# A change to a kernel

A Trainium2 kernel in raw Bass. Each change is traced through the code before it is run; then its result is given, and at the end why.

## The inputs

From the reference program:

~~~python
D_MODEL = 2048
BATCH = 1
SEQ = 256
DEPTH = 1
MIX_WIDTH = D_MODEL
RWKV_WIDTH = MIX_WIDTH // 2
RWKV_HEAD = 64
RWKV_HEADS = RWKV_WIDTH // RWKV_HEAD
DECAY_LORA = 64
AAA_LORA = 64
GATE_LORA = 160
RWKV_LN_EPS = 64e-5
ATT_WIDTH = MIX_WIDTH - RWKV_WIDTH
ATT_HEAD = 128
ATT_HEADS = ATT_WIDTH // ATT_HEAD
ATT_KV_HEADS = 2
IDX_HEADS = 16
IDX_HEAD = 64
TOPK_MAX = 256
Q_BLOCK = 128
ROPE_THETA = 500000.0
N_MEM = 256
CROSS_HEADS = 4
CROSS_HEAD = 128
D_FF = 4 * D_MODEL
NORM_EPS = 1e-5
RWKV_SPLITS = (RWKV_WIDTH, RWKV_WIDTH, RWKV_WIDTH, DECAY_LORA, AAA_LORA, GATE_LORA)
ATT_SPLITS = (ATT_WIDTH, ATT_KV_HEADS * ATT_HEAD, ATT_KV_HEADS * ATT_HEAD,
              IDX_HEADS * IDX_HEAD, IDX_HEAD, IDX_HEADS)
RWKV_COLS = sum(RWKV_SPLITS)
ATT_COLS = sum(ATT_SPLITS)
IN_COLS = RWKV_COLS + ATT_COLS
GRID_W = 64
CTX_LEN = 256
N_MIXERS = 3
N_MOD = 6
EPS = 1e-6
NEG_INF = -1e30
D_FF_2 = 5632
FFN_CONV = 3
CHUNK = 128
A_WIDTH = 2 * D_MODEL
A_GROUPS = 16
NA_HEADS = 16
def setup_inputs(seed=0):
    out = dict(first_inputs(seed))
    for name, value in second_inputs(seed + 1).items():
        if name != "x":
            out[name + "_2"] = value
    return out
def setup_inputs(seed=0):
    import zlib
    import numpy as np
    out = dict(_drawn_inputs(seed))
    spreads = {}
    factors = {'a0': 3.11,
     'k_k': 3.615,
     'lnx_w': 5.928,
     'lnx_b': 6.297,
     'norm_cross': 8.0,
     'norm_mem': 8.0,
     'norm_mlp': 7.546,
     'ffn_conv_b_2': 5.219}
    for name, (base, spread) in spreads.items():
        noise = np.random.default_rng([zlib.crc32(name.encode()), seed]).standard_normal(out[name].shape)
        drawn = base * np.exp(spread * noise) if base else spread * noise
        out[name] = jnp.asarray(drawn.astype(out[name].dtype))
    for name, factor in factors.items():
        out[name] = (out[name] * factor).astype(out[name].dtype)
    return out
~~~

## The kernel

This version passes the check below. Parts that the changes do not touch are left out, as marked.

~~~python
from contextlib import ExitStack
import numpy as np
import concourse.bass as bass
from concourse import mybir
F32 = mybir.dt.float32
F32R = mybir.dt.float32r
I32 = mybir.dt.int32
U8 = mybir.dt.uint8
ALU = mybir.AluOpType
ACT = mybir.ActivationFunctionType
AX_X = mybir.AxisListType.X
P = 128
T = 256
# ... lines 14 to 16 left out
RWT = RW // P
CH = 64
# ... lines 19 to 32 left out
COL = {}
_n = 0
for _name, _w in [("spare", 24), ("norm_mix", DC), ("norm_cross", DC), ("norm_mem", DC), ("norm_mlp", DC), ("norm_final", DC),
                  ("norm_g0", DC), ("norm_g1", DC), ("final_g", DC), ("c", DC), ("ada_b", 96), ("g_v", AWC),
                  ("conv", FF2C * 8), ("mu", 27), ("w0", RWT), ("a0", RWT), ("k_k", RWT), ("k_a", RWT),
                  ("r_k", RWT), ("lnx_w", RWT), ("lnx_b", RWT), ("inv_freq", 2), ("i64", CH),
# ... lines 39 to 43 left out
T_LORA, T_QI, T_Q, T_KA, T_VA, T_K, T_R, T_V = 0, 3, 11, 19, 21, 23, 31, 39
# ... lines 45 to 48 left out
TW = T + 1
# ... lines 50 to 57 left out
    def wait(self, eng, g, i, name):
        eng.wait_ge(self.sems[g], len(self.names) * i + self.order(i).index(name) + 1)
    def done(self, ins, g, name):
        i, k = divmod(self.next[g], len(self.names))
        assert self.order(i)[k] == name, (self.order(i)[k], name)
        self.next[g] += 1
        ins.then_inc(self.sems[g], 1)
def make_mixers(nc, at, sem, A, K, e):
    proj, par, col, one, ps, ident, act_in = (e[x] for x in "proj par col one ps ident act_in".split())
# ... lines 67 to 72 left out
    OS = O2 + 11 * K + 640
# ... lines 74 to 82 left out
    e1 = sets("e1", [P, 4, CH + 1], 7 * K, (O3 + 6 * K + 512, OS + 3 * K))
    rk = sets("rk", [P, 8], 7 * K + 1088, (e["O_HL"] + 9 * K + 768, e["O_HL"] + 9 * K + 800))
    W = 9 * K
    OP = OR + 36 * K
# ... lines 87 to 95 left out
    kq = temps("kq", [P, T], O2 + K, 4 * K, OP + 7 * K, W)
    bp = temps("bp", [P, T], O2 + 2 * K, 4 * K, OP + 8 * K, W)
    e2 = temps("e2", [P, T], O2 + 3 * K, 4 * K, OR + 34 * K, K)
    OC = OP + 18 * K
# ... lines 100 to 104 left out
    mt = lane("mt", [P, 2, CH], OC + 24 * K, K)
    st = lane("st", [P, 2, CH], OC + 24 * K + 512, K)
    pa = lane("pa", [P, 2, 2, P], O2, 2 * K)
    nn = lane("nn", [P, 3, CH], O2 + 4 * K, 768)
    r2 = lane("r2", [P, T], O2 + 5 * K + 512, K)
    y1 = lane("y1", [P, T], O2 + 7 * K + 512, K)
    yq = lane("yq", [P, T], O2 + 9 * K + 512, K)
    rv = lane("rv", [P, 8], O2 + 11 * K + 512, 32)
    mk = at("mk", [P, 9, P], O3)
    blk = at("blk", [P, 2, P], O3 + 4 * K + 512)
    m_tri = mk[:, 0:1, :].to_broadcast([P, 4, P])
    m_start = mk[:, 7:9, :].rearrange("p a b -> p (a b)")
    i64 = par[:, COL["i64"]:COL["i64"] + CH]
    omka = par[:, COL["spare"] + 16:COL["spare"] + 16 + RWT]
    OW = e["O_ACT"] + 16 * K
    tab = at("tab", [P, 4, T], OW)
    tp = at("tp", [P, 3, T], OW + 4 * K)
    posi = at("posi", [P, T], OW + 7 * K, I32)
    kd = at("kd", [P, 2, T], OW + 8 * K)
    rel = lane("rel", [P, 2, 384], OW + 10 * K, 3 * K)
    ki2 = at("ki2", [P, T], OA)
    sc = at("sc", [P, 384], OA + K)
    wk = at("wk", [P, 384], OA + 2 * K + 512)
    rt = lane("rt", [P, 2, T], OA + 4 * K, 2 * K)
    bias = at("bias", [P, 384], e["O_HL"] + 8 * K)
    wi = at("wi", [P, 2, 16], e["O_HL"] + 9 * K + 512)
    m8 = at("m8", [P, 2, 8], e["O_HL"] + 9 * K + 640)
    dead = lambda t: e["O_P"] + (t * TW * 4 + 31) // 32 * 32
    sm = [at(f"sm{j}", [P, 384], dead((T_K, T_R)[j // 4]) + 1536 * (j % 4)) for j in range(8)]
    pt = [at(f"pt{j}", [P, 3, P], dead(T_V) + 1536 * j) for j in range(2)]
    sx_ = at("sx_", [P, 8, 4], dead(T_V) + 3 * K)
    def steps(name, names, later=None):
        return Steps([sem(f"{name}{g}") for g in lanes], names, later)
    PD = steps("prep_d", "km kv kk cs k2 bp bo at b0 bk rt", "km kv cs k2 bp kk bo at b0 bk rt")
    PA = steps("prep_a", "kq gg root sg aa am e1 e2 ta tb tc", "kq root sg aa gg am e1 e2 ta tb tc")
    PT = steps("prep_t", "kn wa g rb bs tr")
    CD = steps("core_d", "l0 l1 x0 t0 x1 z1 x2 z2 x3 z3 x4 z4 x5 r2 mt1 mt2 n0 n1 n2 s2 s3")
    CA = steps("core_a", "ey zw c1 c2 c3 c4 c5 ac y1")
    CT = steps("core_t", "ll ln w p1 q1 p2 q2 p3 q3 p4 q4 p5 q5 au ry mn s1 s2 yy")
    YD = steps("tail_d", "yd ve vi yn yo yg lo")
    YA = steps("tail_a", "yq vr hi")
    YT = steps("tail_t", "va vb")
    lw_in, lw2_in, mk_in, pos_in = sem("lw_in"), sem("lw2_in"), sem("mk_in"), sem("pos_in")
    swapped, kd_in, rt_zero = [sem(f"swapped{g}") for g in range(4)], sem("kd_in"), sem("rt_zero")
    SWAPPED = {}
    for g, names in enumerate((("r2", "q0", "q2", "k0"), ("r3", "q1", "q3"), ("r0",), ("r1",))):
        n = 0
        for name in names:
            n += 64 if name[0] == "r" else 32
            SWAPPED[name] = (g, n)
    pre_d, pre_a, tab_p = sem("pre_d"), sem("pre_a"), sem("tab_p")
    scored = lambda *js: "".join(f"a{j}{hd}{b} " for j in js for hd in range(2) for b in range(2))
    ID = Steps([sem("index_d")], "tb1 r0u r0t r0q r1u r1t r1q ki1 ki2 ki3 wi z r2u r2t r2q " + scored(0) + "r3u r3t r3q " +
               scored(1, 2) + "tb0 q0u q0t q0q " + scored(3) + "q1u q1t q1q " + scored(4, 5) + "q2u q2t q2q " + scored(6) +
               "q3u q3t q3q " + scored(7) + "k0u k0t k0q")
    IA = Steps([sem("index_a")], "s2 s3 s0 s1 rl0 rl1 rl2 rl3 rl4 rl5 rl6 rl7 vt")
    IT = Steps([sem("index_t")], "wt h0 h1 h2 h3 h4 h5 h6 h7 vt")
    JD = Steps([sem("sel_d")], "cp " + " ".join(f"m{r}{b} r{r}{b}" for r in range(8) for b in range(2)) + " eq bi")
    JP = Steps([sem("sel_p")], "c0 c1 d0 d1")
    softmax = lambda k: f"sm{k} ma{k} mb{k} ng{k} "
    top = lambda k: f"ma{k} mb{k} ng{k} "
    HD = Steps([sem("att_d")], "".join(softmax(k) for k in range(4)) + "sm4 sm5 " + top(4) + top(5) + "rc0 rc1 rc2 rc3 rc4 rc5 sm6 " +
               top(6) + softmax(7) + "rc6 lo0 rc7 " + " ".join(f"lo{k}" for k in range(1, 8)))
    HA = Steps([sem("att_a")], "".join(f"ea{k} eb{k} " for k in range(6)) + "pc0 pc1 ea6 eb6 h0 pc2 ea7 eb7 h1 " +
               "".join(f"pc{k + 1} h{k} " for k in range(2, 7)) + "h7")
    HT = Steps([sem("att_t")], "s0 s1 s2 s4 s3 s5 s6 pt0 s7 pt1 o0 " + "".join(f"pt{k + 1} o{k} " for k in range(1, 7)) + "o7")
    HP = Steps([sem("att_p")], " ".join(f"na{k} nb{k}" for k in range(8)))
    RWKV_ALL = len(YD.names) * 4
    def sync(sp):
        for g in lanes:
            CD.wait(sp, g, 3, "r2")
    def loads(act):
        act.dma_start(blk[:, :, :], A["const"][:, C_BLK1:C_BLK1 + 2, :]).then_inc(mk_in, 16)
# ... lines 178 to 185 left out
    tiles = lambda n: (proj[:, T_R + n, 1:TW], proj[:, T_K + n, 1:TW], proj[:, T_V + n, 1:TW])
    chunks = lambda x: x.rearrange("p (c t) -> p c t", t=CH)
    swap = lambda x: x.rearrange("p (b c t) -> p c b t", b=2, c=2)
# ... lines 189 to 207 left out
    def gpsimd(pool, sum_squares):
# ... lines 209 to 220 left out
        pool.dma_start(posi[:, :], A["pos"].to_broadcast([P, T])).then_inc(pos_in, 16)
# ... lines 222 to 243 left out
        swap_halves("r2", T_QI + 4, "r0q")
# ... lines 245 to 254 left out
        for b, (src, pre) in enumerate(((sc, "c"), (bias, "d"))):
# ... lines 256 to 261 left out
        for k in range(8):
            HD.wait(pool, 0, 0, f"rc{k}")
            for b, name in enumerate("ab"):
                v = sm[k][:, 0:P] if b == 0 else sm[k][:, P:384]
                HP.done(pool.tensor_scalar(v, v, sx_[:, k, 2 + b:3 + b], None, ALU.mult), 0, f"n{name}{k}")
    BANKS = [dict(kn=lambda g: 2 * g, wa=lambda g: 2 * g + 1, g=lambda g: 2 * g, rb=lambda g: 4 + 2 * g, bs=lambda g: 2 * g,
                  tr=lambda g: 2 * g, tv=lambda g: 2 * g + 1),
             dict(kn=lambda g: 4 * g + 2, wa=lambda g: 4 * g + 3, g=lambda g: 4 * g + 2, rb=lambda g: 4 * g + 2,
                  bs=lambda g: 4 * g + 3, tr=lambda g: 4 * g + 2, tv=lambda g: 4 * g + 3)]
    def bank(i, g, what):
        return ps[:, BANKS[i > 0][what](g), :]
    def spread_bank(i, g):
        return ps[:, 4 * g + (3 if i < 3 else 2), 0:T]
    def sums_of(i, g):
        return bank(i, g, "kn")[:, 0:4]
    def squares_k_a(act, i):
        for g in lanes:
            n = 2 * i + g
            if i:
                PT.wait(act, g, i - 1, "kn")
            PA.done(act.activation(kq[i][g][:, :], tiles(n)[1], ACT.Square, scale=col("k_k", n)), g, "kq")
    def gate_a(act, i):
        for g in lanes:
            PT.wait(act, g, i, "g")
# ... lines 286 to 291 left out
    def sigmoids_a(act, i):
        for g in lanes:
            n = 2 * i + g
            PT.wait(act, g, i, "wa")
# ... lines 296 to 303 left out
    def decays_a(act, i):
        for g in lanes:
            q = 2 * (i % 2) + g
            PD.wait(act, g, i, "cs")
            PA.done(act.activation(e1[q][:, :, 1:CH + 1], chunks(cs[i][g][:, :]), ACT.Exp, scale=-C_HALF), g, "e1")
            PA.done(act.activation(e2[i][g][:, :], cs[i][g][:, :], ACT.Exp, scale=C_HALF), g, "e2")
    def turned_a(act, i):
        for g in lanes:
            PT.wait(act, g, i, "tr")
# ... lines 313 to 315 left out
            PA.done(act.activation(tm[i][g][:, 1:3, :, :], bank(i, g, "tv").rearrange("p (a b c) -> p a b c", a=2, b=2),
# ... lines 317 to 321 left out
    def packed(x, lv):
        return x.rearrange("p (a n b) -> p a n b", a=4, b=1 << lv)
    def scalar(act, split_first):
        act.wait_ge(pre_d, 2)
        act.dma_start(lwa1[:, 0:2, :, :], A["lora"][2:4].rearrange("n p b c -> p n b c")).then_inc(lw_in, 16)
        act.dma_start(lwa1[:, 2:6, :, :], A["lora"][4:8].rearrange("n p b c -> p n b c")).then_inc(lw2_in, 16)
        def unit(i):
            for g in lanes:
                CA.done(act.activation(xx[g][:, :, :, :].rearrange("p a b c -> p (a b) c"),
                                       i64.unsqueeze(1).to_broadcast([P, 8, CH]), ACT.Copy), g, "ey")
        def applied_v(i):
            for g in lanes:
                CT.wait(act, g, i, "w")
                CA.done(act.activation(aw[i][g][:, :, :, CH:P], ps[:, 4 * g + 2, 0:T].rearrange("p (h b f) -> p h b f", h=2, b=2),
                                       ACT.Copy), g, "zw")
        def product(i, lv):
            for g in lanes:
                CT.wait(act, g, i, f"p{lv}")
                CA.done(act.activation(half(pp[g][:, :, :], lv, 0), packed(ps[:, 4 * g, 0:P], lv), ACT.Copy), g, f"c{lv}")
        def applied(i):
            for g in lanes:
                CT.wait(act, g, i, "au")
                CA.done(act.activation(pa[g][:, :, :, :], ps[:, 4 * g, :].rearrange("p (a b c) -> p a b c", a=2, b=2),
                                       ACT.Copy), g, "ac")
            if i == 3:
                exponentials(4)
            for g in lanes:
                CD.wait(act, g, i, "r2")
                CA.done(act.activation(swap(y1[g][:, :]), ps[:, 4 * g + 1:4 * g + 3, P:T].rearrange("p c (b t) -> p c b t", b=2),
                                       ACT.Copy), g, "y1")
        def variance(i):
            for g in lanes:
                YD.wait(act, g, i, "yd")
                YA.done(act.activation(yq[g][:, :], y1[g][:, :], ACT.Square), g, "yq")
            if i == 3:
                turned_copy(0)
                turned_copy(1)
            for g in lanes:
                YD.wait(act, g, i, "ve")
                YA.done(act.activation(rv[g][:, 0:4], rv[g][:, 0:4], ACT.Sqrt), g, "vr")
        def high(i):
            for g in lanes:
                for z in lanes:
                    YD.wait(act, z, i, "yg")
                YA.done(act.activation(act_in[:, 2 * i + g, 0:T], yq[g][:, :], ACT.Copy), g, "hi")
        def exponentials(k):
            HD.wait(act, 0, 0, f"ng{k}")
            for b in range(2):
                v = sm[k][:, 0:P] if b == 0 else sm[k][:, P:384]
                HA.done(act.activation(v, v, ACT.Exp, bias=sx_[:, k, b:b + 1], accum_out=sx_[:, k, 2 + b:3 + b]),
                        0, f"e{'ab'[b]}{k}")
        def turned_copy(k):
            HT.wait(act, 0, 0, f"pt{k}")
            if k >= 2:
                HT.wait(act, 0, 0, f"o{k - 2}")
            HA.done(act.activation(pt[k % 2][:, :, :], ps[:, 4 * (k % 2) + 1, 0:384].rearrange("p (a b) -> p a b", a=3),
                                   ACT.Copy), 0, f"pc{k}")
# ... lines 379 to 479 left out
    def index_vector(dve, n):
        def d(name, ins, chain=False):
# ... lines 482 to 484 left out
        def rope(name, tile, cosine):
            x = proj[:, tile:tile + 2, 1:TW]
            g, landed = SWAPPED[name]
            table = lambda q: tab[:, q:q + 1, :].to_broadcast([P, 2, T])
# ... lines 489 to 492 left out
        def scaled_tables(k):
            d(f"tb{k}", dve.tensor_tensor(tab[:, 2 * k:2 * k + 2, :], tab[:, 2 * k:2 * k + 2, :],
                                          e["rmix"][:, :].unsqueeze(1).to_broadcast([P, 2, T]), ALU.mult), True)
# ... lines 496 to 502 left out
        if n == 30:
            IA.wait(dve, 0, 0, "s3")
# ... lines 505 to 520 left out
        for at_n, name, tile, table in ((38, "r2", T_QI + 4, 2), (40, "r3", T_QI + 6, 2), (46, "q0", T_Q, 0),
# ... lines 522 to 535 left out
        if n == 72:
            dve.wait_ge(mk_in, 32)
            dve.tensor_scalar(omka, col("k_a", 0, RWT), -1.0, 1.0, ALU.mult, ALU.add).then_inc(pre_d, 1)
            for q in range(2):
                ins = dve.memset(e1[q][:, :, 0:1], 1.0)
# ... lines 541 to 558 left out
        def jd(name, ins, chain=False):
# ... lines 560 to 577 left out
    def index_tensor(pe, g, s):
# ... lines 579 to 587 left out
        if (g, s) == (3, 5):
            evacuated(3)
            pe.wait_ge(pre_a, 3)
            for b in range(2):
                ins = pe.transpose(ps[:, 3, b * P:(b + 1) * P], proj[:, T_KI, 1 + b * P:1 + (b + 1) * P], ident[:, :])
# ... lines 593 to 623 left out
        if (g, s) == (7, 3):
            evacuated(7)
            for v in range(2):
                for b in range(2):
                    ins = pe.transpose(ps[:, 1, (2 * v + b) * P:(2 * v + b + 1) * P],
                                       proj[:, T_VA + v, 1 + b * P:1 + (b + 1) * P], ident[:, :])
# ... lines 630 to 654 left out
    def pd(dve, i, g, name, ins, chain=False):
# ... lines 656 to 658 left out
    def norm_k_d(dve, i):
        for g in lanes:
            PT.wait(dve, g, i, "kn")
            if i == 0:
                PA.wait(dve, g, i, "gg")
            pd(dve, i, g, "km", dve.tensor_scalar(rk[2 * (i % 2) + g][:, 0:4], sums_of(i, g), 1e-24, None, ALU.max))
# ... lines 665 to 669 left out
    def key_d(dve, i):
        for g in lanes:
            n = 2 * i + g
            PT.wait(dve, g, i, "rb")
            pd(dve, i, g, "kk", dve.scalar_tensor_tensor(kk[i][g][:, :], tiles(n)[1], col("k_k", n), bank(i, g, "rb")[:, 0:T],
# ... lines 675 to 679 left out
    def bonus_d(dve, i):
        for g in lanes:
            n = 2 * i + g
            PA.wait(dve, g, i, "am")
            pd(dve, i, g, "k2", dve.tensor_tensor(tb[i][g][:, 1, :], tiles(n)[1], am[i][g][:, :], ALU.mult), True)
            pd(dve, i, g, "bp", dve.scalar_tensor_tensor(bp[i][g][:, :], tiles(n)[0], col("r_k", n), tb[i][g][:, 1, :],
                                                    ALU.mult, ALU.mult))
    def bonus_v_d(dve, i):
        for g in lanes:
            PT.wait(dve, g, i, "bs")
            pd(dve, i, g, "bo", dve.tensor_tensor(bo[2 * (i % 2) + g][:, :], bank(i, g, "bs")[:, 0:T], tiles(2 * i + g)[2], ALU.mult))
    def decayed_d(dve, i, which=lanes):
        for g in which:
            q = 2 * (i % 2) + g
            PA.wait(dve, g, i, "e2")
            for c in range(2):
                ins = dve.scalar_tensor_tensor(chunks(ar[q][:, 0, :])[:, 1 - c:4:2, :], chunks(kk[i][g][:, :])[:, c:4:2, :], -1.0,
                                               e1[q][:, c:4:2, 0:CH], ALU.mult, ALU.mult)
            pd(dve, i, g, "at", ins)
            pd(dve, i, g, "b0", dve.tensor_tensor(tb[i][g][:, 0, :], kk[i][g][:, :], aa[i][g][:, :], ALU.mult))
    def grown_d(dve, i, which=lanes):
        for g in which:
            q = 2 * (i % 2) + g
            PD.wait(dve, g, i, "b0")
            pd(dve, i, g, "bk", dve.tensor_tensor(bk[q][:, :, :], tb[i][g][:, :, :], e2[i][g][:, :].unsqueeze(1).to_broadcast([P, 2, T]),
                                             ALU.mult))
            pd(dve, i, g, "rt", dve.tensor_tensor(chunks(ar[q][:, 1, :]), chunks(tiles(2 * i + g)[0]), e1[q][:, :, 1:CH + 1],
                                             ALU.mult))
    def vector(dve, split_first):
        for q in (2, 3):
            ins = dve.memset(e1[q][:, :, 0:1], 1.0)
# ... lines 711 to 713 left out
        def cd(i, g, name, ins, chain=False):
            CD.done(ins, g, name)
            if chain:
                CD.wait(dve, g, i, name)
        level = lambda lv, w: half_of(mk[:, lv + 1, w * CH:(w + 1) * CH].bitcast(I32), lv, w).unsqueeze(1)
        def masked(i, g):
            CT.wait(dve, g, i, "ll")
            for hd in range(2):
                cd(i, g, f"l{hd}", dve.tensor_tensor(lm[g][:, hd, :, :], tri(ps[:, 4 * g + 2 + hd, :]), m_tri, ALU.mult))
        def first(i):
            for g in lanes:
                CA.wait(dve, g, i, "ey")
                CT.wait(dve, g, i, "ln")
                for w, name in enumerate(("x0", "t0")):
                    cd(i, g, name, dve.copy_predicated(xx[g][:, w, :, w:CH:2].rearrange("p (h b) c -> p h b c", h=2),
                                                       mk[:, 1, w * CH + w:(w + 1) * CH:2].bitcast(I32).unsqueeze(1).unsqueeze(1)
                                                       .to_broadcast([P, 2, 2, CH // 2]),
                                                       ps[:, 4 * g:4 * g + 2, w * P:w * P + CH].rearrange("p h (b c) -> p h b c", b=2)))
        def doubled(i, lv):
            for w in range(2) if lv < 5 else (1,):
                for g in lanes:
                    if w == 0 or lv == 5:
                        CT.wait(dve, g, i, f"q{lv}")
                    cd(i, g, f"z{lv}" if w and lv < 5 else f"x{lv}", dve.copy_predicated(
                        half(xx[g][:, w, :, :], lv, w), level(lv, w).to_broadcast([P, 4, CH >> (lv + 1), 1 << lv]),
                        packed(ps[:, 4 * g + 1, 0:P] if w else ps[:, 4 * g, T:T + P], lv)))
        def state(i):
            for g in lanes:
                q = 2 * (i % 2) + g
                CT.wait(dve, g, i, "ry")
                cd(i, g, "r2", dve.tensor_tensor(swap(r2[g][:, :]), ps[:, 4 * g + 1:4 * g + 3, 0:P]
                                                 .rearrange("p c (b t) -> p c b t", b=2), swap(ar[q][:, 1, :]), ALU.add))
            for g in lanes:
                q = 2 * (i % 2) + g
                CT.wait(dve, g, i, "mn")
                b3, b0 = ps[:, 4 * g + 3, :], ps[:, 4 * g, :]
                cd(i, g, "mt1", dve.tensor_tensor(mt[g][:, 0, :], b0[:, 0:CH], i64, ALU.add))
                cd(i, g, "mt2", dve.tensor_tensor(mt[g][:, 1, :], b3[:, 0:CH], i64, ALU.add))
                for c, v in enumerate((b3[:, CH:2 * CH], b0[:, CH:2 * CH], b3[:, 2 * CH:3 * CH])):
                    cd(i, g, f"n{c}", dve.tensor_scalar(nn[g][:, c, :], v, e1[q][:, c, CH:CH + 1], None, ALU.mult), c == 2)
            for c in (1, 2):
                if i < 3:
                    (decayed_d, grown_d)[c - 1](dve, i + 1, (1,))
                for g in lanes:
                    q = 2 * (i % 2) + g
                    CT.wait(dve, g, i, f"s{c}")
                    cd(i, g, f"s{c + 1}", dve.scalar_tensor_tensor(
                        st[g][:, c - 1, :], ps[:, 4 * g + 1, CH * (c - 1):CH * c], e1[q][:, c, CH:CH + 1],
                        nn[g][:, c, :], ALU.mult, ALU.add))
        def yd_(i, g, name, ins, chain=False):
            YD.done(ins, g, name)
            if chain:
                YD.wait(dve, g, i, name)
        def outputs(i):
            for g in lanes:
                CT.wait(dve, g, i, "yy")
                CA.wait(dve, g, i, "y1")
                yd_(i, g, "yd", dve.tensor_tensor(y1[g][:, CH:T], ps[:, 4 * g, CH:T], y1[g][:, CH:T], ALU.add))
            if i == 3:
                reciprocal(4)
                reciprocal(5)
                scaled(6)
        def variance(i):
            for g in lanes:
                YT.wait(dve, g, i, "va")
                yd_(i, g, "ve", dve.tensor_scalar(rv[g][:, 0:4], ps[:, 4 * g, T:T + 4], 1.0 / CH, EPS_HEAD, ALU.mult, ALU.add))
        def inverse(i):
# ... lines 781 to 783 left out
        def normed(i):
            for g in lanes:
# ... lines 786 to 789 left out
                y = y1[g][:, :]
                YT.wait(dve, g, i, "vb")
                yd_(i, g, "yn", dve.scalar_tensor_tensor(y, y, col("lnx_w", n), spread_bank(i, g), ALU.mult, ALU.mult), True)
                yd_(i, g, "yo", dve.scalar_tensor_tensor(y, y, col("lnx_b", n), bo[q][:, :], ALU.add, ALU.add), True)
                yd_(i, g, "yg", dve.tensor_tensor(yq[g][:, :], y, gg[q][:, :], ALU.mult))
        def low_part(i):
            for g in lanes:
                n = 2 * i + g
                YA.wait(dve, g, i, "hi")
                yd_(i, g, "lo", dve.tensor_tensor(act_in[:, n, T:2 * T], yq[g][:, :], act_in[:, n, 0:T].bitcast(F32),
                                                  ALU.subtract))
        def hd_(name, ins, chain=False):
# ... lines 802 to 859 left out
                tops(5)
                for k in range(4):
                    reciprocal(k)
            state(i)
            outputs(i)
            if more:
                masked(i + 1, 0)
            variance(i)
            if more:
                masked(i + 1, 1)
            inverse(i)
            if more:
                first(i + 1)
            else:
                tops(6)
            normed(i)
        for k in range(8):
            if k < 2:
                reciprocal(k + 6)
            if k == 1:
                low_part(3)
            if k == 5:
                split_first(0, 0)
            HA.wait(dve, 0, 0, f"h{k}")
            hd_(f"lo{k}", dve.tensor_tensor(act_in[:, 8 + k, T:2 * T], ps[:, 4 * (k % 2), 0:T],
                                            act_in[:, 8 + k, 0:T].bitcast(F32), ALU.subtract))
    lora_in = lambda q: proj[:, T_LORA + q, 1:TW]
    rows = lambda c: slice(CH * c, CH * c + CH)
    def norm_k_t(pe, i):
        for g in lanes:
            PA.wait(pe, g, i, "kq")
            if i:
                CA.wait(pe, g, i - 1, "zw")
            for b in range(2):
                ins = pe.matmul(sums_of(i, g)[:, 2 * b:2 * b + 2], kq[i][g][:, b * P:(b + 1) * P], blk[:, 0, 0:P:CH],
                         start=True, stop=True)
            PT.done(ins, g, "kn")
    def lora_t(pe, i):
        for g in lanes:
            if i > 1:
                YD.wait(pe, g, i - 2, "yn")
        for g in lanes:
            n, o = 2 * i + g, slice(g * T, (g + 1) * T)
            for k in range(2):
                r = rows(k)
                ins = pe.matmul(bank(i, k, "wa")[:, o], lwa(n, k)[r, :], lora_in(0)[r, :], start=True, stop=True)
            PT.done(ins, g, "wa")
    def gate_t(pe, i):
        for g in lanes:
            n = 2 * i + g
            if i:
                PD.wait(pe, g, i, "km")
            pe.matmul(bank(i, g, "g")[:, T:2 * T], lwa(n, 2), lora_in(1), start=True, stop=False)
            PT.done(pe.matmul(bank(i, g, "g")[:, T:2 * T], lwa(n, 3), lora_in(2), start=False, stop=True), g, "g")
    def spread(pe, out, x):
        for b in range(2):
            for hd in range(2):
                ins = pe.matmul(out[rows(hd), b * P:(b + 1) * P], x[:, 2 * b + hd:2 * b + hd + 1].to_broadcast([P, CH]), ident[:, :],
                         start=True, stop=True)
        return ins
    def spread_k_t(pe, i):
        for g in lanes:
            PD.wait(pe, g, i, "kv")
            if i:
                PA.wait(pe, g, i, "gg")
            PT.done(spread(pe, bank(i, g, "rb")[:, 0:T], rk[2 * (i % 2) + g][:, 4:8]), g, "rb")
    def bonus_t(pe, i):
        for g in lanes:
            PD.wait(pe, g, i, "bp")
            for z in lanes:
                PA.wait(pe, z, i, "aa")
            PT.done(pe.matmul(bank(i, g, "bs")[:, 0:T], blk[:, 0, :], bp[i][g][:, :], start=True, stop=True), g, "bs")
    def turn_t(pe, i, which=lanes):
        for g in which:
            q = 2 * (i % 2) + g
            if i:
                CA.wait(pe, g, i - 1, "y1")
                CD.wait(pe, g, i - 1, "n2")
            PD.wait(pe, g, i, "rt")
            for w, x in enumerate((ar[q], bk[q])):
                for b in range(2):
                    pe.transpose(bank(i, g, "tr")[:, (2 * w + b) * P:(2 * w + b + 1) * P], x[:, 0, b * P:(b + 1) * P],
                                 ident[:, :])
            for b in range(2):
                pe.transpose(bank(i, g, "tv")[:, b * P:(b + 1) * P], bk[q][:, 1, b * P:(b + 1) * P], ident[:, :])
                ins = pe.matmul(bank(i, g, "tv")[:, T + b * P:T + (b + 1) * P],
                                tiles(2 * i + g)[2][:, b * P:(b + 1) * P], blk[:, 1, :], start=True, stop=True)
            PT.done(ins, g, "tr")
    def tensor(pe):
        mm = pe.matmul
        HC = CH // 2
        four = [(hd, b) for hd in range(2) for b in range(2)]
        quads = [(w, b, hd, cc) for w in range(2) for b in range(2) for hd in range(2) for cc in range(2)]
        def unused(bank, n):
            for _ in range(n):
                mm(ps[:, bank, 384:512], blk[:, 0, :], blk[:, 0, :], start=True, stop=True)
        def chunk_products(i):
            for g in lanes:
                q = 2 * (i % 2) + g
                PA.wait(pe, g, i, "tc")
                if i == 0:
                    PA.wait(pe, 1, i, "tc")
                if i == 0 and g:
                    unused(0, 5)
                    pe.wait_ge(e["evac_done"], e["p_done"])
                av = ar[q].rearrange("p a (c t) -> p (a c) t", t=CH)
                for w, b, hd, cc in quads:
                    c = 2 * b + cc
                    o = (2 * w + b) * P
                    ins = mm(ps[rows(cc), 4 * g + 2 + hd, o:o + P], bk[q][rows(hd), w, CH * c:CH * c + CH],
                             av[rows(hd), c ^ 1:5 + c:4 + c - (c ^ 1), :], start=True, stop=True)
                CT.done(ins, g, "ll")
        def first(i):
            for g in lanes:
# ... lines 974 to 979 left out
                for turned, b, hd, cc in quads:
                    c = 2 * b + cc
                    o = P * turned + CH // 2 * b
                    n_, t_ = av[rows(hd), c ^ 1, :], bk[q][rows(hd), 0, CH * c:CH * c + CH]
                    ins = mm(ps[rows(cc ^ turned), 4 * g + hd, o:o + CH // 2], t_ if turned else n_,
                             n_[:, 1:CH:2] if turned else t_[:, 0:CH:2], start=True, stop=True)
                CT.done(ins, g, "ln")
        def applied_v(i):
            for g in lanes:
                if i == 0 and g:
                    unused(3, 6)
                CD.wait(pe, g, i, "l1")
                for u, (hd, b) in enumerate(four):
                    for cc in range(2):
                        ins = mm(ps[rows(1 - cc), 4 * g + 2, u * CH:(u + 1) * CH], lm[g][rows(cc), hd, 2 + b, 0:CH],
                                 tm[i][g][rows(cc), 2, b, CH * hd:CH * hd + CH], start=True, stop=True)
                CT.done(ins, g, "w")
        def product(i, lv):
            for g in lanes:
                CD.wait(pe, g, i, "t0" if lv == 1 else f"x{lv - 1}")
                for u, (hd, b) in enumerate(four):
                    for cc in range(2):
                        ins = mm(ps[rows(1 - cc), 4 * g, u * HC:(u + 1) * HC], lm[g][rows(cc), hd, b, 0:CH],
                                 half_of(xx[g][rows(cc), 0, u, :], lv, 0), start=True, stop=True)
                CT.done(ins, g, f"p{lv}")
        def doubled(i, lv):
            for g in lanes:
                CA.wait(pe, g, i, f"c{lv}")
                if lv > 1:
                    CD.wait(pe, g, i, f"z{lv - 1}")
                for u in range(4):
                    for cc in range(2):
                        k, f = rows(cc), rows(1 - cc)
                        if lv < 5:
                            mm(ps[k, 4 * g, T + u * HC:T + (u + 1) * HC], xx[g][f, 1, u, :], half_of(pp[g][f, u, :], lv, 0),
                               start=True, stop=True)
                        ins = mm(ps[f, 4 * g + 1, u * HC:(u + 1) * HC], pp[g][f, u, :], half_of(xx[g][f, 1, u, :], lv, 1),
                                 start=True, stop=True)
                CT.done(ins, g, f"q{lv}")
        def applied(i):
            for g in lanes:
                CD.wait(pe, g, i, "x5")
                CA.wait(pe, g, i, "zw")
                for u, (hd, b) in enumerate(four):
                    for cc in range(2):
                        f = rows(1 - cc)
                        ins = mm(ps[rows(cc), 4 * g, u * P:(u + 1) * P], xx[g][f, 1, u, :], aw[i][g][f, hd, b, :], start=True, stop=True)
                CT.done(ins, g, "au")
            for g in lanes:
                CA.wait(pe, g, i, "ac")
                if i < 3:
                    PD.wait(pe, g, i + 1, "bo")
                else:
                    HD.wait(pe, 0, 0, f"sm{4 + g}")
                for b in range(2):
                    o, y = slice(b * CH, b * CH + CH), slice(P + b * CH, P + b * CH + CH)
                    for step in range(3):
                        for hd in range(2):
                            for cc in range(2):
                                k, f, n = rows(cc), rows(hd), 4 * g + 1 + cc
                                if step == 0:
                                    mm(ps[f, n, o], pa[g][k, hd, b, 0:CH], lm[g][k, hd, b, CH:P], start=True, stop=True)
                                elif step == 1:
                                    mm(ps[f, n, y], pa[g][k, hd, b, CH:P], lm[g][k, hd, b, CH:P], start=True, stop=False)
                                else:
                                    ins = mm(ps[f, n, y], tm[i][g][k, 2, b, CH * hd:CH * hd + CH], lm[g][k, hd, 2 + b, CH:P],
                                             start=False, stop=True)
                CT.done(ins, g, "ry")
            for g in lanes:
                for step, c, hd in [(0, 1, 0), (0, 2, 0), (0, 1, 1), (0, 2, 1)] + [
                        (step, c, hd) for cs_ in ((0, 1), (2,)) for step in (1, 2) for hd in range(2) for c in cs_]:
                    o, b, f = rows(c % 2), c // 2, rows(hd)
                    bank, n_at = 4 * g + (0 if c == 1 else 3), (1, 1, 2)[c] * CH
                    if step == 0:
                        mm(ps[f, bank, 0:CH], pa[g][o, hd, b, 0:CH], tm[i][g][o, 0, b, f], start=True, stop=True)
                    elif step == 1:
                        mm(ps[f, bank, n_at:n_at + CH], tm[i][g][o, 0, b, f], pa[g][o, hd, b, CH:P], start=True, stop=False)
                    else:
                        ins = mm(ps[f, bank, n_at:n_at + CH], tm[i][g][o, 1, b, f], tm[i][g][o, 2, b, f], start=False, stop=True)
                CT.done(ins, g, "mn")
            for c in (1, 2):
                if c == 2 and i < 3:
                    turn_t(pe, i + 1, (0,))
                for g in lanes:
                    if i == 3 and (c, g) != (1, 0):
                        unused(2, 4)
                    CD.wait(pe, g, i, "n2" if c == 1 else "s2")
                    if c == 1:
                        CA.wait(pe, g, i, "y1")
                    for hd in range(2):
                        f = rows(hd)
                        s = nn[g][f, 0, :] if c == 1 else st[g][f, 0, :]
                        ins = mm(ps[f, 4 * g + 1, CH * (c - 1):CH * c], mt[g][f, c - 1, :], s, start=True, stop=True)
                    CT.done(ins, g, f"s{c}")
            for g in lanes:
                if i == 3 and g == 0:
                    unused(2, 4)
                CD.wait(pe, g, i, "s3")
                for hd in range(2):
                    f = rows(hd)
                    for c in range(1, 4):
                        s = nn[g][f, 0, :] if c == 1 else st[g][f, c - 2, :]
                        ins = mm(ps[f, 4 * g, CH * c:CH * c + CH], s, r2[g][f, CH * c:CH * c + CH], start=True, stop=True)
                CT.done(ins, g, "yy")
        def variance(i):
            for g in lanes:
                YA.wait(pe, g, i, "yq")
                for b in range(2):
                    ins = mm(ps[:, 4 * g, T + 2 * b:T + 2 * b + 2], yq[g][:, b * P:(b + 1) * P], blk[:, 0, 0:P:CH],
                             start=True, stop=True)
                YT.done(ins, g, "va")
        def inverse(i):
            for g in lanes:
                YD.wait(pe, g, i, "vi")
                YT.done(spread(pe, spread_bank(i, g), rv[g][:, 4:8]), g, "vb")
        def scores(k):
            if k < 2:
                CA.wait(pe, k, 3, "zw")
            elif k < 4:
                YD.wait(pe, k - 2, 2, "yn")
            elif k < 6:
                HD.wait(pe, 0, 0, f"sm{k - 4}")
            else:
                CA.wait(pe, k % 2, 3, "y1")
                CD.wait(pe, k % 2, 3, "n2")
            for b in range(2):
                ins = mm(ps[:, (2, 6, 3, 7)[k % 4], b * P:b * P + P * (b + 1)], proj[:, T_Q + k, 1 + b * P:1 + (b + 1) * P],
                         proj[:, T_KA + k // 4, 1:1 + P * (b + 1)], start=True, stop=True)
            HT.done(ins, 0, f"s{k}")
        def turned_p(k):
            HP.wait(pe, 0, 0, f"nb{k}")
            if k >= 2:
                HA.wait(pe, 0, 0, f"pc{k - 2}")
            for b in range(3):
                ins = pe.transpose(ps[:, 4 * (k % 2) + 1, b * P:(b + 1) * P], sm[k][:, b * P:(b + 1) * P], ident[:, :])
            HT.done(ins, 0, f"pt{k}")
        chunk_products(0)
        first(0)
        for i in range(4):
# ... lines 1119 to 1182 left out
def schedule(loop, iters, lens, split, evac, primed=0, ahead=None, aside=None, tail_first=False, early=None, first=None, firsts=3):
    S, R = sum(lens), RING + 1
    due, end = {}, 0
    for g, ln in enumerate(lens):
# ... lines 1187 to 1228 left out
def staged(t, *stages):
    for s, f in enumerate(stages):
# ... lines 1231 to 1237 left out
class Lin:
    def __init__(self, n0, g0, lens, iters):
        self.n0, self.g0, self.lens, self.iters, self.S = n0, g0, lens, iters, sum(lens)
        self.ends = [sum(lens[:k + 1]) for k in range(len(lens))]
        assert n0 % RING == 0 and self.S % RING == 0 and (iters == 1 or len(lens) % 2 == 0)
    def slot(self, i, p):
        return self.n0 + i * self.S + p
# ... lines 1245 to 1248 left out
    def bank(self, g, t):
        return 4 * ((self.g0 + g) % 2) + t
def build(nc, A, out):
# ... lines 1252 to 1260 left out
    def at(name, shape, off, dt=F32, end=None):
# ... lines 1262 to 1270 left out
    O_TMP = O_PAR + (NPAR * 4 + 31) // 32 * 32
# ... lines 1272 to 1286 left out
    ident = at("ident", [P, P], O_TMP + 10 * K)
# ... lines 1288 to 1324 left out
    ps = ctx.enter_context(nc.psum_tensor("ps", [P, 8, 512], F32))
# ... lines 1326 to 1365 left out
    NORM = {nm: k for k, nm in enumerate(["mix", "mem", "cross", "mlp", "final", "g0", "g1", "out"])}
# ... lines 1367 to 1370 left out
    XP = {nm: 16 * k for k, nm in enumerate(["mix", "mem", "cross", "mlp", "g0", "g1"])}
# ... lines 1372 to 1409 left out
    mixer = make_mixers(nc, at, sem, A, K, dict(O_HI=O_HI, O_ACT=O_ACT, O_KV=O_KV, proj=proj, par=par,
                                                col=col, one=one, ps=ps, ident=ident, act_in=act_in, rmix=rmix, nt=nt,
# ... lines 1412 to 1422 left out
    XT = Steps([x_t], "s0 s1 s2 s3 pt0 pt1 pt2 pt3 o0 o1 o2 o3")
# ... lines 1424 to 1475 left out
    def cross_turned(pe, k):
# ... lines 1477 to 1479 left out
        for b in range(2):
            for m in range(2):
                ins = pe.transpose(ps[:, turned_bank(k), (2 * m + b) * P:(2 * m + b + 1) * P], sx[:, k, b, m * P:(m + 1) * P],
                                   ident[:, :])
# ... lines 1484 to 1531 left out
    def shape(dve, k):
        for gr in range(4 * k, 4 * k + 4):
            dve.wait_ge(mixed, gr + 1)
            for q in range(2):
                dve.scalar_tensor_tensor(
                    vmix[:, 2 * gr + q, :].rearrange("p (n t) -> p n t", n=2),
                    ps[:, mix_bank(k) + gr % 4, q * T:(q + 1) * T].rearrange("p (n t) -> p n t", n=2),
                    col("g_v", 2 * gr + q), bsb[:, gr:gr + 1, :].to_broadcast([P, 2, P]), ALU.mult, ALU.add)\
# ... lines 1540 to 1557 left out
    def _(sp):
# ... lines 1559 to 1569 left out
        def stream(n0, n1):
            with sp.Fori(0, (n1 - n0) // 4) as q:
                for r in range(4):
                    load(n0 + 4 * q + r, r)
        first = L["mix_out"].n0
# ... lines 1575 to 1586 left out
        sp.dma_start(ident[:, :], A["const"][:, C_ID, :]).then_inc(const_in, 16)
# ... lines 1588 to 1592 left out
        def stream_with_ada(n0, m0, count):
            with sp.Fori(0, (count - 4) // 4) as q:
                for r in range(8):
                    if r % 2 == 0:
                        load_ada(m0 + 4 * q + r // 2, r // 2)
                    load(n0 + 4 + 8 * q + r, r % 4)
            for r in range(4):
                load_ada(m0 + count - 4 + r, r)
                load(n0 + 2 * count - 4 + r, r)
        mlp, a_v, uo = L["mlp"], L["a_v"], L["a_uo"]
        stream(first + 4, mlp.n0 + 4)
        sp.wait_ge(mixer["lo"], mixer["lo_all"])
        stream_with_ada(mlp.n0, 0, ADA_MLP)
        stream(a_v.n0, a_v.n0 + 4)
        stream_with_ada(a_v.n0, ADA_MLP, ADA_V)
        stream(uo.n0, uo.n0 + 68)
        sp.wait_ge(mixed, 16)
        stream_with_ada(uo.n0 + 64, ADA_MLP + ADA_V, ADA_V)
        stream(L["ffn"].n0, NSLOT)
        for k, (b, c, n, e) in enumerate(OUT):
# ... lines 1613 to 1616 left out
    def _(pool):
# ... lines 1618 to 1620 left out
        def sum_squares(nm):
            n0 = SQ[nm][0]
# ... lines 1623 to 1626 left out
            for m in range(n0, SQ[nm][1] - (4 if nm == "mlp" else 0)):
                q = m - n0
# ... lines 1629 to 1644 left out
        def gains_in(k):
            pool.wait_ge(gate_in, k * GATE_IN + 16)
            pool.dma_start(gate_row[:, :, :].rearrange("p a f -> p (a f)"), gates[k:k + 1, :].to_broadcast([P, D])).then_inc(gate_in, 16)
# ... lines 1648 to 1655 left out
    def _(act):
        loop = looped(act)
        def split(lin):
            def f(i, p):
                r = p % RING
                act.wait_ge(w_landed[r], 16 * (lin.n0 // 4 + i * (lin.S // 4) + p // 4 + 1))
# ... lines 1662 to 1668 left out
        def squares(src, dst, n0, chunks=range(DC)):
            for j in chunks:
                if j >= 4:
                    act.wait_ge(ss_done, n0 + j - 3)
# ... lines 1673 to 1798 left out
        act.dma_start(one(cbc[:, :, :]), A["crow"].to_broadcast([P, D])).then_inc(c_in, 16)
# ... lines 1800 to 1810 left out
        def cross_norm(i, p):
            if p == CROSS_AT:
                norm("cross")
            if 5 <= p <= 8:
                act.wait_ge(slot_used, L["k"].n0 + RING)
# ... lines 1816 to 1866 left out
        act.dma_start(nfrow[:, :, :].rearrange("p a f -> p (a f)"), A["nfrow"].to_broadcast([P, D])).then_inc(nf_in, 16)
# ... lines 1868 to 1942 left out
        def gate_beside(i, p):
            if (i, p) == (0, 17):
                act.wait_ge(ada_sum, 4 + 192)
                act.dma_start(fgrow[:, :, :].rearrange("p a f -> p (a f)"), A["fgrow"].to_broadcast([P, D])).then_inc(fg_in, 16)
# ... lines 1947 to 1952 left out
    def _(dve):
# ... lines 1954 to 1974 left out
        def sum_two_slots_on(n0):
            def f(i, p):
                if p % 2 and p < 67 and (p, n0 + 32 * i) not in ((65, 96), (65, ADA_MLP + 32)):
                    if p == 5:
                        sum_ada(n0 + 32 * i)
                    sum_ada(n0 + 32 * i + (p - 3) // 2)
            return f
        def add(lin, i, g, t, dst, count=1):
# ... lines 1983 to 2310 left out
        def beside(i, p):
            for k, (g, s) in enumerate(MIX_AT):
# ... lines 2313 to 2356 left out
    def _(pe):
        pe.sem_inc(slot_used, RING)
        def group(lin, i, g, x, ready, aside=None, tiles=4):
# ... lines 2360 to 2366 left out
            def narrows(s):
                pe.wait_ge(lo_done, lin.slot(i, p0 + s) + 1 + RING)
                for c in range(2):
                    for t in range(tiles):
                        ins = narrow(s, c, t)
                ins.then_inc(slot_used, 1)
            for s in range(n - 1):
# ... lines 2374 to 2377 left out
                for c in range(2):
# ... lines 2379 to 2382 left out
                    for t in range(tiles):
# ... lines 2384 to 2400 left out
            for t in range(tiles):
# ... lines 2402 to 2405 left out
                if t < tiles - 1:
                    ins.then_inc(tile_done, 1 if t < tiles - 2 else 5 - tiles)
# ... lines 2408 to 2462 left out
        def turn(nm, js):
            for j in js:
                if j < DC:
# ... lines 2466 to 2469 left out
                    for b in range(2):
                        ins = pe.transpose(turned_at(nm, j)[:, b * P:(b + 1) * P], xs[:, j, b, :], ident[:, :])
# ... lines 2472 to 2482 left out
        def stat(nm, after=None, parts=("ss", 12, 13, 14, 15)):
# ... lines 2484 to 2505 left out
        def spread(nm):
            b = spread_bank[nm]
            pe.wait_ge(rstd_done, RS[nm])
            for c in range(2):
                ins = pe.transpose(ps[:, b, c * P:(c + 1) * P], nt[:, 4, c:c + 1].to_broadcast([P, P]), ident[:, :])
            ins.then_inc(spread_done, 1)
        pe.wait_ge(cols_zero, 3)
        def warm(n, bank=stat_bank["mix"] + 2):
# ... lines 2514 to 2564 left out
        def mlp_norm(i):
            def f(g, s):
# ... lines 2567 to 2577 left out
                for k in range(2):
                    if (i, g, s) == (0, k + 1, 4):
                        pe.wait_ge(evac_done, 8 + 4 * (L["mlp"].g0 + k + 1))
                        for j in range(8 * k, 8 * k + 8):
                            for b in range(2):
                                o = (j % 2) * T + b * P
                                ins = pe.transpose(ps[:, L["mlp"].bank(k, j // 2 % 4), o:o + P], h[:, j, b * P:(b + 1) * P], ident[:, :])
# ... lines 2585 to 2634 left out
def _slots(w, groups):
    rows = w.shape[0]
    outs = []
    for cols in groups:
# ... lines 2639 to 2641 left out
        outs.append(g.reshape(rows // 256, 2, P, 512).transpose(0, 2, 1, 3).reshape(rows // 256, P, SLOT))
# ... lines 2643 to 2646 left out
def _arrays(x):
# ... lines 2648 to 2691 left out
    for q, (width, half) in enumerate(((128, 16), (64, 8))):
# ... lines 2693 to 2695 left out
    par[np.arange(P), COL["i64"] + np.arange(P) % CH] = 1
# ... lines 2697 to 2700 left out
    same = i[:, None] // CH == i[None, :] // CH
# ... lines 2702 to 2705 left out
    for hd in range(2):
# ... lines 2707 to 2721 left out
    tiles = lambda w: w.reshape(w.shape[0], RWT, P).transpose(1, 0, 2)
    lora[:, 0:64, 0] = tiles(f["w_decay_up"][0])
    lora[:, 64:128, 1] = tiles(f["a_up"][0])
    lora[:, :, 2] = tiles(f["g_up"][0][0:128])
    lora[:, 0:32, 3] = tiles(f["g_up"][0][128:160])
# ... lines 2727 to 2745 left out
~~~

## The check

Each version is built for the chip and then run in the instruction-level simulator with its race detector on. The run must end, and the outputs must be finite and agree with the reference within bounds. A version can fail by a data race, a semaphore race, a deadlock, NaN or inf, wrong values, a read of memory that it has not written, or a refusal by the build. The simulator fills memory that was never written with NaN and refuses most reads of bytes that still belong to an earlier tile.

## Change 1, to the kernel above

~~~diff
--- before.py
+++ after.py
@@ -885,15 +885,18 @@
                                             act_in[:, 8 + k, 0:T].bitcast(F32), ALU.subtract))
     lora_in = lambda q: proj[:, T_LORA + q, 1:TW]
     rows = lambda c: slice(CH * c, CH * c + CH)
+    quarters = [(b, hd, th) for b in range(2) for hd in range(2) for th in range(2)]
+    def head_sums(pe, out, x):
+        for b, hd, th in quarters:
+            ins = pe.matmul(out[rows(th), 2 * b + hd:2 * b + hd + 1], x[rows(hd), b * P + th * CH:b * P + (th + 1) * CH],
+                            blk[rows(hd), 0, hd * CH:hd * CH + 1], start=True, stop=True)
+        return ins
     def norm_k_t(pe, i):
         for g in lanes:
             PA.wait(pe, g, i, "kq")
             if i:
                 CA.wait(pe, g, i - 1, "zw")
-            for b in range(2):
-                ins = pe.matmul(sums_of(i, g)[:, 2 * b:2 * b + 2], kq[i][g][:, b * P:(b + 1) * P], blk[:, 0, 0:P:CH],
-                         start=True, stop=True)
-            PT.done(ins, g, "kn")
+            PT.done(head_sums(pe, sums_of(i, g), kq[i][g]), g, "kn")
     def lora_t(pe, i):
         for g in lanes:
             if i > 1:
@@ -912,10 +915,10 @@
             pe.matmul(bank(i, g, "g")[:, T:2 * T], lwa(n, 2), lora_in(1), start=True, stop=False)
             PT.done(pe.matmul(bank(i, g, "g")[:, T:2 * T], lwa(n, 3), lora_in(2), start=False, stop=True), g, "g")
     def spread(pe, out, x):
-        for b in range(2):
-            for hd in range(2):
-                ins = pe.matmul(out[rows(hd), b * P:(b + 1) * P], x[:, 2 * b + hd:2 * b + hd + 1].to_broadcast([P, CH]), ident[:, :],
-                         start=True, stop=True)
+        for b, hd, th in quarters:
+            ins = pe.matmul(out[rows(hd), b * P + th * CH:b * P + (th + 1) * CH],
+                            x[rows(th), 2 * b + hd:2 * b + hd + 1].to_broadcast([CH, CH]), ident[rows(th), th * CH:(th + 1) * CH],
+                            start=True, stop=True)
         return ins
     def spread_k_t(pe, i):
         for g in lanes:
@@ -942,8 +945,10 @@
                                  ident[:, :])
             for b in range(2):
                 pe.transpose(bank(i, g, "tv")[:, b * P:(b + 1) * P], bk[q][:, 1, b * P:(b + 1) * P], ident[:, :])
-                ins = pe.matmul(bank(i, g, "tv")[:, T + b * P:T + (b + 1) * P],
-                                tiles(2 * i + g)[2][:, b * P:(b + 1) * P], blk[:, 1, :], start=True, stop=True)
+            for b, hd, th in quarters:
+                o = T + b * P + hd * CH
+                ins = pe.matmul(bank(i, g, "tv")[rows(th), o:o + CH], tiles(2 * i + g)[2][rows(hd), b * P + th * CH:b * P + (th + 1) * CH],
+                                blk[rows(hd), 1, hd * CH:(hd + 1) * CH], start=True, stop=True)
             PT.done(ins, g, "tr")
     def tensor(pe):
         mm = pe.matmul
@@ -1084,10 +1089,7 @@
         def variance(i):
             for g in lanes:
                 YA.wait(pe, g, i, "yq")
-                for b in range(2):
-                    ins = mm(ps[:, 4 * g, T + 2 * b:T + 2 * b + 2], yq[g][:, b * P:(b + 1) * P], blk[:, 0, 0:P:CH],
-                             start=True, stop=True)
-                YT.done(ins, g, "va")
+                YT.done(head_sums(pe, ps[:, 4 * g, T:T + 4], yq[g]), g, "va")
         def inverse(i):
             for g in lanes:
                 YD.wait(pe, g, i, "vi")
~~~

### Trace

1. The diff, hunk by hunk.
- Hunk 1 adds `quarters` (b, hd, th) and `head_sums`. `norm_k_t` now issues eight K=64, M=64, N=1 matmuls into `sums_of(i, g)` in the "kn" bank, reading `kq` and `blk[:, 0]`; "kn" is incremented on the last.
- Hunk 2 turns `spread` into eight K=64, M=64, N=64 matmuls, reading `x[rows(th)]` and `ident[rows(th)]`. The callers are "rb" and "vb".
- Hunk 3 turns the two `blk[:, 1, :]` matmuls of `turn_t` into eight quarter matmuls into the "tv" bank, columns 256 to 511, placed after both transposes; "tr" is incremented on the last.
- Hunk 4 makes `variance` call `head_sums` into `ps[:, 4g, T:T+4]`, with "va" on the last.

2. Waits and counts. No wait line is removed. Each `done` still fires once per (i, g) under the same name, so the assert in `Steps.done` and all wait values hold. The Trainium skill, "TensorE: Matmul & The Clock Gate", states that matmuls start and end in program order, so an increment on the last one covers the seven before it. No new SBUF or PSUM space is taken. `kq`, `yq`, `rk`, `rv`, `blk` and `ident` are read in sub-ranges of what was read before, behind the same waits.

3. Operand legality. `rows(c)` gives partitions 0:64 or 64:128. In `head_sums` both inputs start at 64·hd and the output at 64·th. In `spread` both inputs start at 64·th and the output at 64·hd. In `turn_t` both inputs start at 64·hd. Both inputs of each matmul therefore share a start partition, and every start is 0 or 64, as tile positions require. Shapes in `head_sums`: lhsT [64, 64], rhs [64, 1], out [64, 1]. The column count falls from 2 to 1; for plain fp32 operands the Trainium skill does not say that one column is refused, so a build refusal stays an open, smaller risk.

4. Values of `head_sums`. Before: out[t, 2b+j] = Σ_p kq[p, bP+t]·blk[p, 0, 64j]. After: out[64th+t', 2b+hd] = Σ over p in rows(hd) of x[p, bP+64th+t']·blk[p, 0, 64hd]. These agree if `blk[:, 0]` is block diagonal by head. `bonus_t` uses `blk[:, 0, :]` as a per-head sum and the host forms `same = i[:, None] // CH == i[None, :] // CH`, which fits. All 128 partitions by 4 columns are written: (0,0,0) gives rows 0:64, column 0; (0,0,1) rows 64:128, column 0; (1,1,1) rows 64:128, column 3.

5. Values of `spread`. Before: out[64hd+m, bP+t] = x[t, 2b+hd]. After: out[64hd+m, bP+64th+t'] = Σ over p in rows(th) of x[p, 2b+hd]·ident[p, 64th+t'] = x[64th+t', 2b+hd]. The two are equal, and columns 0 to 255 are covered on both halves.

6. Values of `turn_t`. Before: out[t, T+bP+j] = Σ_p v[p, bP+t]·blk[p, 1, j]. After, only the diagonal blocks of `blk[:, 1]` are used. The host lines that fill `blk[:, 1]` are left out; the result is equal if that matrix is block diagonal by head.

7. Written bits. Every new matmul has `start=True, stop=True`, so each overwrites its own output and clears only bits. Could one clear an open group? An open group nearby is in `gate_t`, start then stop back to back with nothing between them. Data already in the bank keeps its values.

8. Row tiles against banks. The Trainium skill, "PSUM — Partial Sum Buffer", states that different row tiles may not write one bank at the same time, that software must synchronise them, and that two such writes into one bank and quadrant gave error 1004 or silently wrong sums. Program order of completion does not keep them apart, because row tiles run concurrently. How does the passing code place its K=64 matmuls?
- `chunk_products` and `first`: row tile `rows(hd)`, bank `4*g + 2 + hd` or `4*g + hd`, one bank per row tile.
- `lora_t`: row tile `rows(k)`, bank `bank(i, k, "wa")`.
- `applied_v`, `product`, `doubled`: row tile `rows(cc)` with output `rows(1 - cc)`, so each row tile owns its own quadrants of the shared bank.
- "ry": row tile `rows(cc)`, bank `4*g + 1 + cc`.
- "mn": row tile `rows(c % 2)`; c=1 goes to bank 4g, c=0 and 2 to bank 4g+3.
Each of these keeps two row tiles off one bank and quadrant.

9. `head_sums` by hand, i=0, g=0, bank `kn` = 0:
- (0,0,0): row tile 0, partitions 0:64, column 0.
- (0,0,1): row tile 0, partitions 64:128, column 0.
- (0,1,0): row tile 64, partitions 0:64, column 1.
- (0,1,1): row tile 64, partitions 64:128, column 1.
- (1,0,0): row tile 0, partitions 0:64, column 2.
Matmuls one and three write bank 0, quadrants 0 and 1, from row tiles 0 and 64. Is there a wait between them? The loop body of `head_sums` holds only `pe.matmul`, and the sole increment is on the eighth. The four tiles (0,0), (0,64), (64,0), (64,64) occupy disjoint parts of the array and can be in flight together. The conflict is present on the first call, and again for g=1 in bank 2, for i=1 to 3 in banks 2 and 6, and in `variance` in banks 0 and 4.

10. `spread` by hand, "rb" at i=0, g=0, bank 4: (0,0,0) has row tile 0, output partitions 0:64, columns 0:64; (0,0,1) has row tile 64, output partitions 0:64, columns 64:128. These are adjacent matmuls from different row tiles into the same bank and quadrants, 64 columns each, unsynchronised. Before the change both used all 128 rows. The same pair occurs in `spread_bank` 3, 7, 2 and 6.

11. `turn_t` by hand, i=0, g=0, bank `tv` = 1: (0,0,0) has row tile 0, partitions 0:64, columns 256:320; (0,1,0) has row tile 64, partitions 0:64, columns 320:384. Again one bank and quadrant pair is written from two row tiles with one other-quadrant matmul between them and no semaphore.

12. Weighing. Counts, coverage and the arithmetic of steps 4 and 5 hold, and nothing can deadlock. The fault shown by the printed lines is the unordered pair of TensorE writes from different row tiles into one PSUM bank and quadrant. It stands in the instruction stream on every schedule, is first met in `head_sums` under `norm_k_t` at i=0, and repeats in all four changed places. Below it rank a refusal of the one-column matmul or of the tiles by the build, and wrong values should `blk[:, 1]` have off-diagonal blocks. The forecast is a PSUM bank conflict reported as a data race.

Verdict before the run: it fails with a data race (chance of passing: 22 in 100).

### Result

The version failed with a data race.

~~~text
PsumBankConflict: PSUM bank conflict (core 0): PE WRITE(ps) and the earlier PE WRITE(ps) both use PSUM bank 0, partitions 0-31, and nothing orders them: the earlier instruction is PE instruction #1263 and engine PE is only synchronized with PE instructions through #1230. PSUM collision: two Tensor Engine matmuls from different row tiles (stationary operands at SBUF partitions 0 and 64, tiling mode 64x64) write the same PSUM bank quadrant (partitions 0-63 and 0-63) without ordering. The PE array runs different row tiles of one tiling mode concurrently; on trn2 this is NRT error 1004 (PSUM_COLLISION) at 4 or more fp32 columns per matmul and silently wrong sums at 1-2 columns.
Prior Instruction I-13907 :  PE Matmult wait:S[prep_a0]>=1 out=[dt.float32@ps_set:[[4096, 64], [1, 1]]] in=[dt.float32@blk_193_set:[[256, 64], [1, 1]], dt.float32@kq_0_150_set:[[256, 64], [1, 64]]] start_tensor_calc=True stop_tensor_calc=True tile_size=(64, 64) tile_position=(0, 0) 
Current Instruction I-13909 :  PE Matmult out=[dt.float32@ps_set+1:[[4096, 64], [1, 1]]] in=[dt.float32@blk_193_set+16448:[[256, 64], [1, 1]], dt.float32@kq_0_150_set+16384:[[256, 64], [1, 64]]] start_tensor_calc=True stop_tensor_calc=True tile_size=(64, 64) tile_position=(64, 0) 
Prior Instruction Traceback:
  File 
~~~

## Trying a fix

Step 9 found it: I-13907 at tile (0, 0) and I-13909 at (64, 0) are its matmuls (0,0,0) and (0,1,0) in bank 0. Steps 10 and 11 hold likewise. A completion wait must separate the row tiles in all four places.

~~~diff
--- before.py
+++ after.py
@@ -138,5 +138,5 @@
     PD = steps("prep_d", "km kv kk cs k2 bp bo at b0 bk rt", "km kv cs k2 bp kk bo at b0 bk rt")
     PA = steps("prep_a", "kq gg root sg aa am e1 e2 ta tb tc", "kq root sg aa gg am e1 e2 ta tb tc")
-    PT = steps("prep_t", "kn wa g rb bs tr")
+    PT = steps("prep_t", "kn0 kn wa g rb0 rb bs tr0 tr")
     CD = steps("core_d", "l0 l1 x0 t0 x1 z1 x2 z2 x3 z3 x4 z4 x5 r2 mt1 mt2 n0 n1 n2 s2 s3")
     CA = steps("core_a", "ey zw c1 c2 c3 c4 c5 ac y1")
@@ -144,5 +144,5 @@
     YD = steps("tail_d", "yd ve vi yn yo yg lo")
     YA = steps("tail_a", "yq vr hi")
-    YT = steps("tail_t", "va vb")
+    YT = steps("tail_t", "va0 va vb0 vb")
     lw_in, lw2_in, mk_in, pos_in = sem("lw_in"), sem("lw2_in"), sem("mk_in"), sem("pos_in")
     swapped, kd_in, rt_zero = [sem(f"swapped{g}") for g in range(4)], sem("kd_in"), sem("rt_zero")
@@ -886,10 +886,17 @@
     lora_in = lambda q: proj[:, T_LORA + q, 1:TW]
     rows = lambda c: slice(CH * c, CH * c + CH)
-    quarters = [(b, hd, th) for b in range(2) for hd in range(2) for th in range(2)]
-    def head_sums(pe, out, x):
-        for b, hd, th in quarters:
-            ins = pe.matmul(out[rows(th), 2 * b + hd:2 * b + hd + 1], x[rows(hd), b * P + th * CH:b * P + (th + 1) * CH],
-                            blk[rows(hd), 0, hd * CH:hd * CH + 1], start=True, stop=True)
-        return ins
+    def quarters(pe, order, i, g, name, quarter):
+        for row in range(2):
+            for b in range(2):
+                for c in range(2):
+                    ins = quarter(row, b, c)
+            if row == 0:
+                order.done(ins, g, name + "0")
+                order.wait(pe, g, i, name + "0")
+        order.done(ins, g, name)
+    def head_sums(pe, order, i, g, name, out, x):
+        quarters(pe, order, i, g, name, lambda hd, b, th: pe.matmul(
+            out[rows(th), 2 * b + hd:2 * b + hd + 1], x[rows(hd), b * P + th * CH:b * P + (th + 1) * CH],
+            blk[rows(hd), 0, hd * CH:hd * CH + 1], start=True, stop=True))
     def norm_k_t(pe, i):
         for g in lanes:
@@ -897,5 +904,5 @@
             if i:
                 CA.wait(pe, g, i - 1, "zw")
-            PT.done(head_sums(pe, sums_of(i, g), kq[i][g]), g, "kn")
+            head_sums(pe, PT, i, g, "kn", sums_of(i, g), kq[i][g])
     def lora_t(pe, i):
         for g in lanes:
@@ -915,10 +922,9 @@
             pe.matmul(bank(i, g, "g")[:, T:2 * T], lwa(n, 2), lora_in(1), start=True, stop=False)
             PT.done(pe.matmul(bank(i, g, "g")[:, T:2 * T], lwa(n, 3), lora_in(2), start=False, stop=True), g, "g")
-    def spread(pe, out, x):
-        for b, hd, th in quarters:
-            ins = pe.matmul(out[rows(hd), b * P + th * CH:b * P + (th + 1) * CH],
-                            x[rows(th), 2 * b + hd:2 * b + hd + 1].to_broadcast([CH, CH]), ident[rows(th), th * CH:(th + 1) * CH],
-                            start=True, stop=True)
-        return ins
+    def spread(pe, order, i, g, name, out, x):
+        quarters(pe, order, i, g, name, lambda th, b, hd: pe.matmul(
+            out[rows(hd), b * P + th * CH:b * P + (th + 1) * CH],
+            x[rows(th), 2 * b + hd:2 * b + hd + 1].to_broadcast([CH, CH]), ident[rows(th), th * CH:(th + 1) * CH],
+            start=True, stop=True))
     def spread_k_t(pe, i):
         for g in lanes:
@@ -926,5 +932,5 @@
             if i:
                 PA.wait(pe, g, i, "gg")
-            PT.done(spread(pe, bank(i, g, "rb")[:, 0:T], rk[2 * (i % 2) + g][:, 4:8]), g, "rb")
+            spread(pe, PT, i, g, "rb", bank(i, g, "rb")[:, 0:T], rk[2 * (i % 2) + g][:, 4:8])
     def bonus_t(pe, i):
         for g in lanes:
@@ -946,9 +952,8 @@
             for b in range(2):
                 pe.transpose(bank(i, g, "tv")[:, b * P:(b + 1) * P], bk[q][:, 1, b * P:(b + 1) * P], ident[:, :])
-            for b, hd, th in quarters:
-                o = T + b * P + hd * CH
-                ins = pe.matmul(bank(i, g, "tv")[rows(th), o:o + CH], tiles(2 * i + g)[2][rows(hd), b * P + th * CH:b * P + (th + 1) * CH],
-                                blk[rows(hd), 1, hd * CH:(hd + 1) * CH], start=True, stop=True)
-            PT.done(ins, g, "tr")
+            quarters(pe, PT, i, g, "tr", lambda hd, b, th: pe.matmul(
+                bank(i, g, "tv")[rows(th), T + b * P + hd * CH:T + b * P + (hd + 1) * CH],
+                tiles(2 * i + g)[2][rows(hd), b * P + th * CH:b * P + (th + 1) * CH],
+                blk[rows(hd), 1, hd * CH:(hd + 1) * CH], start=True, stop=True))
     def tensor(pe):
         mm = pe.matmul
@@ -1090,9 +1095,9 @@
             for g in lanes:
                 YA.wait(pe, g, i, "yq")
-                YT.done(head_sums(pe, ps[:, 4 * g, T:T + 4], yq[g]), g, "va")
+                head_sums(pe, YT, i, g, "va", ps[:, 4 * g, T:T + 4], yq[g])
         def inverse(i):
             for g in lanes:
                 YD.wait(pe, g, i, "vi")
-                YT.done(spread(pe, spread_bank(i, g), rv[g][:, 4:8]), g, "vb")
+                spread(pe, YT, i, g, "vb", spread_bank(i, g), rv[g][:, 4:8])
         def scores(k):
             if k < 2:
~~~

Row tile 0 finishes its four matmuls, increments the lane's semaphore, and TensorE waits before row tile 64 starts. Consumers still wait on the last quarter. The extra names raise PT from 6 to 9 counts per step and YT from 2 to 4, and named waits follow. A left-out raw count, an unordered neighbour such as the next `first` in bank 4g, or off-diagonal values in `blk[:, 1]` remain smaller risks. Chance of passing: 83 in 100.

The patched version passed the check.

The run confirms that a completion wait between the two row tiles removes the conflict with all quarters kept; the patched version was not run on a chip. It cures the fault and gives up the overlap of the two row tiles within each call. "A completion wait must separate the row tiles" is too strong: separate banks or quadrants also satisfy the rule. The message reported `head_sums` alone; no run tested the hunks for `spread` and `turn_t` singly.

## Why change 1 failed

The deciding rule is in the message and on the PSUM page that step 8 names: TensorE writes from different row tiles of one tiling mode into one bank and quadrant need synchronisation, even at different columns. Before the change each of these matmuls spanned all 128 rows, so there was one row tile and nothing to keep apart.

A chip would meet the same fault: both sources give silently wrong sums at 1-2 columns, as here, and error 1004 at 4 or more, as for the 64-column quarters.

The trace in hindsight. Step 9 decided it, naming the first and third matmul of `head_sums`, the pair reported.

Step 8 is false for one of the two matmuls in `doubled`: "row tile `rows(cc)` with output `rows(1 - cc)`". The matmul into bank 4g does write the half opposite its inputs, but the one into bank 4g+1 has inputs and output both on `f = rows(1 - cc)`; each row tile still owns its quadrants in each bank.

The doubt of step 3 is settled: the one-column matmul built. Steps 4 and 6 rested on left-out lines that fill `blk`; the patched version keeps the quartered form, and its outputs agreed with the reference within bounds. "First met" in step 12 rested on a left-out call order; the message fits it.

To carry over. When a change splits a matmul into smaller row tiles, list row tile, PSUM bank and output quadrants for each matmul. Writes from two different row tiles of one tiling mode into one bank and quadrant must be ordered by a wait for the earlier one's completion, direct or through other waits, or by an explicit drain, even when their columns differ; separate banks or quadrants need no such ordering.
